# A change to a kernel

A Trainium2 kernel in raw Bass. Each change is traced through the code before it is run; then its result is given, and at the end why.

## The inputs

From the reference program:

~~~python
D_MODEL = 1024
BATCH = 1
SEQ = 1024
DEPTH = 1
POOL_WINDOWS = (2, 4, 8, 16)
N_POOL_GROUPS = len(POOL_WINDOWS)
POOL_WIDTH = D_MODEL
POOL_GROUP = POOL_WIDTH // N_POOL_GROUPS
HEAD_DIM = 64
N_Q_HEADS = D_MODEL // HEAD_DIM
N_KV_HEADS = 2
GQA_GROUP = N_Q_HEADS // N_KV_HEADS
WINDOW = 128
BLOCK = 128
ROPE_DIM = HEAD_DIM // 4
ROPE_THETA = 500000.0
Q_WIDTH = N_Q_HEADS * HEAD_DIM
KV_WIDTH = N_KV_HEADS * HEAD_DIM
D_FF = 2816
CONV_WIDTH = 3
EPS = 1e-6
IN_WIDTH = POOL_WIDTH + Q_WIDTH + 2 * KV_WIDTH + 2 * D_MODEL
DEPTH_2 = 2
CTX_LEN = 256
GRID_W = 64
Q_BLOCK = 128
ROPE_THETA_2 = 10000.0
NORM_EPS = 1e-6
N_MIXERS = 2
GQA_HEADS = 16
GQA_KV_HEADS = 4
GQA_GROUP_2 = GQA_HEADS // GQA_KV_HEADS
GQA_HEAD_DIM = 64
GQA_WIDTH = GQA_HEADS * GQA_HEAD_DIM
GQA_KV_WIDTH = GQA_KV_HEADS * GQA_HEAD_DIM
GQA_IN_COLS = 2 * GQA_KV_WIDTH + 2 * GQA_WIDTH
GQA_CTX_COLS = 2 * GQA_KV_WIDTH
MLA_HEADS = 16
MLA_NOPE = 64
MLA_ROPE = 32
MLA_V = 64
MLA_Q_LORA = 384
def setup_inputs(seed=0):
    out = dict(first_inputs(seed))
    for name, value in second_inputs(seed + 1).items():
        if name != "x":
            out[name + "_2"] = value
    return out
def setup_inputs(seed=0):
    import zlib
    import numpy as np
    out = dict(_drawn_inputs(seed))
    spreads = {}
    factors = {'b_gate': 2.956,
     'q_norm': 8.0,
     'k_norm': 8.0,
     'sinks': 8.0,
     'conv_b': 4.179,
     'ctx_2': 8.0,
     'c_ctx_2': 4.734,
     'l0_b_mod_2': 8.0,
     'l0_norm_2': 8.0,
     'l0_q_norm_2': 8.0,
     'l0_k_norm_2': 8.0,
     'l1_b_mod_2': 8.0,
     'l1_norm_2': 8.0,
     'l1_kv_a_norm_2': 8.0,
     'l1_q_a_norm_2': 8.0,
     'l1_w_q_b_2': 5.495,
     'l1_q_norm_2': 8.0,
     'l1_k_nope_norm_2': 8.0,
     'l1_k_rope_norm_2': 8.0}
    for name, (base, spread) in spreads.items():
        noise = np.random.default_rng([zlib.crc32(name.encode()), seed]).standard_normal(out[name].shape)
        drawn = base * np.exp(spread * noise) if base else spread * noise
        out[name] = __import__('jax').numpy.asarray(drawn.astype(out[name].dtype))
    for name, factor in factors.items():
        out[name] = (out[name] * factor).astype(out[name].dtype)
    return out
~~~

## The kernel

This version passes the check below. Parts that the changes do not touch are left out, as marked.

~~~python
from contextlib import ExitStack
import numpy as np
import concourse.bass as bass
from concourse import mybir
F32 = mybir.dt.float32
R32 = mybir.dt.float32r
I32 = mybir.dt.int32
ALU = mybir.AluOpType
ACT = mybir.ActivationFunctionType
AX = mybir.AxisListType
P = 128
D = 1024
KT = D // P
S = 1024
CTX = 256
N = S + CTX
C = 512
# ... lines 18 to 26 left out
CHUNKS_ALL = [(0, C), (C, C), (S, CTX)]
# ... lines 28 to 76 left out
def mixed_program(nc, A, out):
    ctx = ExitStack()
    with ctx:
        def sem(name):
            return ctx.enter_context(nc.semaphore(name))
# ... lines 82 to 100 left out
        blocks = base.sb("blocks", [P, P], R32)
        zero = base.sb("zero", [P, 1])
        PBX = ctx.enter_context(nc.psum_tensor("PBX", [P, 3 * C], F32))
        PB = [PBX[:, b * C:b * C + C] for b in range(3)]
        PMX = ctx.enter_context(nc.psum_tensor("PMX", [P, 3 * C], F32))
        PD = [ctx.enter_context(nc.psum_tensor(f"PD{b}", [P, C], F32)) for b in range(2)]
        BANK = [PB[0][:, :], PB[1][:, :], PB[2][:, :], PMX[:, 0:C], PMX[:, C:2 * C], PMX[:, 2 * C:3 * C]]
        SIDE = [PD[0][:, :], PD[1][:, :]]
        def vec(name, k=0, rows=P):
            at = VEC_AT[name] + k
            return VEC[0:rows, at:at + 1]
# ... lines 112 to 150 left out
        def split_panel(pool, st, s, pair, used, idx):
            pool.wait_ge(w_loaded[s], pair * 16 + 16)
# ... lines 153 to 157 left out
            pool.tensor_tensor(w_lo[s][:, 0:st.cols], w_stage[s][:, 0:st.cols],
                               w_hi[s][:, 0:st.cols].bitcast(F32), ALU.subtract).then_inc(w_split, 1)
        def split_hi(act, st, s, pair, used, idx, cols=None):
            cols = st.cols if cols is None else cols
            act.wait_ge(w_loaded[s], pair * 16 + 16)
# ... lines 163 to 165 left out
        def split_lo(dve, st, s, idx, cols=None):
            cols = st.cols if cols is None else cols
            dve.wait_ge(w_hi_done, idx + (st.p0 + 1))
            dve.tensor_tensor(w_lo[s][:, 0:cols], w_stage[s][:, 0:cols], w_hi[s][:, 0:cols].bitcast(F32),
                              ALU.subtract).then_inc(w_split, 1)
# ... lines 171 to 181 left out
        def split_stream(pool, st, norm=None):
# ... lines 183 to 199 left out
        def ring_sp(sp, st, beside=None):
# ... lines 201 to 218 left out
        def project(pe, st, chunks, HH, HL, banks, kt=KT, ready=None, beside=None, first=None, sums=None, tail=None):
# ... lines 220 to 281 left out
        def add_residual(dve, st, chunks, banks, gate=None, beside=None, to=None):
            U = 2 * len(chunks)
            dve.wait_ge(unit_evac, EVAC_CREDIT + st.u0)
            def body(i, last):
                for u in range(U):
# ... lines 287 to 290 left out
                    ps = BANK[u % banks][:, 0:n]
                    if gate is None:
                        dve.tensor_tensor(x, ps, x, ALU.add).then_inc(unit_evac, 1)
# ... lines 294 to 303 left out
        def setup_sp(sp):
            for k in range(KT):
                sp.dma_start(X0[:, k, 0:C], A["x"][:, k, 0:C]).then_inc(x_loaded[0], 16)
            sp.dma_start(VEC[:, :], A["vec"]).then_inc(vec_loaded, 16)
# ... lines 308 to 346 left out
        def mods_finish(dve, l):
# ... lines 348 to 353 left out
            dve.scalar_tensor_tensor(out=MOD_A[l][:, :, :], in0=MOD[:, 24 * l + 8:24 * l + 16, :], scalar=1.0,
                                     in1=g, op0=ALU.add, op1=ALU.mult).then_inc(mod_params, 1)
            dve.wait_ge(mod_params, l + 1)
        norm_sems = [sem(f"norm_{x}") for x in ("squares", "sum", "rsqrt", "scaled", "hi", "lo")]
        norms_before = [0, 0]
        class Norm:
            def __init__(self, name, scope, chunks, gain, shift, HH, HL, src, first=0, kt=KT, dim=D, ring=4):
# ... lines 361 to 366 left out
                self.sq, self.acc, self.rs, self.t, self.hi, self.lo = norm_sems
# ... lines 368 to 370 left out
            def act(self, act, loaded=None):
                kt = self.kt
                act.preload_act_table_set(LN_EXP)
                def square(ci, k):
# ... lines 375 to 378 left out
                    if j >= self.RING:
                        act.wait_ge(self.acc, self.j0 + j - self.RING + 1)
                    act.activation(self.SQ[j % self.RING][:, 0:n], self.src[:, self.first + k, o:o + n], ACT.Square)\
                       .then_inc(self.sq, 1)
                for k in range(kt):
                    square(0, k)
                for ci, (o, n) in enumerate(self.chunks):
# ... lines 386 to 388 left out
                    act.wait_ge(self.acc, self.j0 + (ci + 1) * kt)
                    if ci >= 2:
                        act.wait_ge(self.t, self.j0 + (ci - 1) * kt)
                    r = self.RS[ci % 2][:, 0:n]
                    act.activation(r, SIDE[ci % 2][:, 0:n], ACT.Ln, bias=EPS, scale=1.0 / self.dim).then_inc(self.rs, 1)
                    act.wait_ge(self.rs, 2 * (self.c0 + ci) + 1)
                    act.activation(r, r, ACT.Exp, scale=-0.5).then_inc(self.rs, 1)
                    for k in range(kt):
                        j = ci * kt + k
                        act.wait_ge(self.t, self.j0 + j + 1)
# ... lines 399 to 402 left out
            def pe(self, pe):
                for ci, (o, n) in enumerate(self.chunks):
                    if ci >= 2:
                        pe.wait_ge(self.rs, 2 * (self.c0 + ci) - 2)
                    elif ci == 0 and self.c0:
                        pe.wait_ge(self.rs, 2 * self.c0)
                    for k in range(self.kt):
                        j = ci * self.kt + k
                        pe.wait_ge(self.sq, self.j0 + j + 1)
                        pe.matmul(SIDE[ci % 2][:, 0:n], ones[:, :].bitcast(F32), self.SQ[j % self.RING][:, 0:n],
                                  start=(k == 0), stop=(k == self.kt - 1)).then_inc(self.acc, 1)
            def ready(self, pe):
                return lambda c, k: pe.wait_ge(self.lo, self.j0 + c * self.kt + k + 1)
            def dve(self, dve):
                for ci, (o, n) in enumerate(self.chunks):
                    dve.wait_ge(self.rs, 2 * (self.c0 + ci) + 2)
                    def low(k):
                        j = ci * self.kt + k
                        dve.wait_ge(self.hi, self.j0 + j + 1)
                        dve.scalar_tensor_tensor(out=self.HL[:, k, o:o + n], in0=self.T[j % 2][:, 0:n],
                                                 scalar=self.shift(k, ci), in1=self.HH[:, k, o:o + n].bitcast(F32),
                                                 op0=ALU.add, op1=ALU.subtract).then_inc(self.lo, 1)
                    for k in range(self.kt):
                        j = ci * self.kt + k
                        if j >= 2:
                            dve.wait_ge(self.lo, self.j0 + j - 1)
                        elif self.j0:
                            dve.wait_ge(self.lo, self.j0)
                        dve.scalar_tensor_tensor(out=self.T[j % 2][:, 0:n], in0=self.src[:, self.first + k, o:o + n],
                                                 scalar=self.gain(k, ci), in1=self.RS[ci % 2][:, 0:n],
                                                 op0=ALU.mult, op1=ALU.mult).then_inc(self.t, 1)
# ... lines 434 to 436 left out
        ahead_sems = [sem(f"ahead_{x}") for x in ("squares", "added", "sums", "rsqrt", "scaled", "hi", "lo")]
        ahead_before = [0, 0, 1]
        class NormAhead:
            def __init__(self, st, chunks, gain, shift, T):
# ... lines 441 to 444 left out
                self.sq, self.acc, self.sum, self.rs, self.t, self.hi, self.lo = ahead_sems
# ... lines 446 to 451 left out
            def act_squares(self, act):
                U, upp = 2 * self.nch, self.st.upp
                def square(i, u):
# ... lines 455 to 459 left out
                    act.activation(SQ[u % 2][:, 0:n], X[:, bass.ds(i * 2 + s, 1), o:o + n].rearrange("p o n -> p (o n)"),
                                   ACT.Square).then_inc(self.sq, 1)
# ... lines 462 to 474 left out
            def pool_add(self, pool, i, s, x):
# ... lines 476 to 478 left out
                pool.wait_ge(self.sq, i * U + (self.j0 + u + 1))
                pool.wait_ge(self.acc, i * U + (self.a0 + u + 1))
                pool.tensor_tensor(ACC[:, o:o + n], ACC[:, o:o + n], SQ[u % 2][:, 0:n], ALU.add).then_inc(self.acc, 1)
            def pe_sum(self, pe, c):
                o, n = self.chunks[c]
                if c == 2:
                    pe.wait_ge(self.rs, 2 * self.c0 + 2)
                pe.wait_ge(self.acc, self.a0 + 1 + (KT - 1) * self.nch + self.order.index(c) + 1)
                pe.matmul(SIDE[c % 2][:, 0:n], ones[:, :].bitcast(F32), ACC[:, o:o + n], start=True, stop=True).then_inc(self.sum, 1)
            def act_rsqrt(self, act, c):
# ... lines 489 to 491 left out
                act.activation(r, SIDE[c % 2][:, 0:n], ACT.Ln, bias=EPS, scale=1.0 / D).then_inc(self.rs, 1)
                act.wait_ge(self.rs, 2 * (self.c0 + c) + 1)
                act.activation(r, r, ACT.Exp, scale=-0.5).then_inc(self.rs, 1)
# ... lines 495 to 504 left out
            def ready(self, pe):
                return lambda c, k: pe.wait_ge(self.lo, self.j0 + c * KT + k + 1)
            def dve(self, dve):
                for c, (o, n) in enumerate(self.chunks):
                    dve.wait_ge(self.rs, 2 * (self.c0 + c) + 2)
                    def low(k):
                        j = self.j0 + c * KT + k
                        dve.wait_ge(self.hi, j + 1)
                        dve.scalar_tensor_tensor(out=self.HL[:, k, o:o + n], in0=self.T[k % 2][:, 0:n],
                                                 scalar=self.shift(k, c), in1=self.HH[:, k, o:o + n].bitcast(F32),
                                                 op0=ALU.add, op1=ALU.subtract).then_inc(self.lo, 1)
                    for k in range(KT):
# ... lines 517 to 519 left out
                        dve.scalar_tensor_tensor(out=self.T[k % 2][:, 0:n], in0=X[:, k, o:o + n], scalar=self.gain(k, c),
                                                 in1=ACC[:, o:o + n], op0=ALU.mult, op1=ALU.mult).then_inc(self.t, 1)
# ... lines 522 to 556 left out
        def pool_pe(pe):
            project(pe, STREAM["u"], CHUNKS_X, HH, HL, 4, ready=norm1.ready(pe), first="together")
            st = STREAM["pool"]
            for g in range(4):
# ... lines 561 to 563 left out
                for m in range(2):
                    for c, (o, n) in enumerate(CHUNKS_X):
                        u = g * 4 + m * 2 + c
                        unit_begin(pe, st.u0 + u, 4)
                        for k in range(2):
                            w = slice(k * 256 + m * P, k * 256 + m * P + P)
                            mm = split3(pe, BANK[u % 4], w_hi[s][:, w], w_lo[s][:, w],
                                        POOLH[:, 2 * g + k, o:o + n], POOLL[:, 2 * g + k, o:o + n], k == 0, k == 1)
                        mm.then_inc(units_done, 1)
        def pool_act(act):
            st, sp_ = STREAM["u"], STREAM["pool"]
            def mixed(u):
                act.wait_ge(units_done, sp_.u0 + u + 1)
                tile = u // 2
                act.activation(MIX[:, tile, (u % 2) * C:(u % 2) * C + C], BANK[u % 4], ACT.Copy,
                               scale=vec("pool_scale", tile)).then_inc(unit_evac, 1)
            for j in range(8):
                if j:
                    act.wait_ge(pool_res, j)
                for c in range(2):
                    u = 2 * j + c
                    act.wait_ge(units_done, st.u0 + u + 1)
                    act.activation(UP[:, PAD + c * C:PAD + c * C + C], BANK[u % 4], ACT.Copy).then_inc(unit_evac, 1)
# ... lines 587 to 596 left out
        def pool_dve(dve):
# ... lines 598 to 602 left out
            for j in range(8):
# ... lines 604 to 614 left out
                dve.tensor_tensor(src[:, PAD:2 * PAD], src[:, PAD:2 * PAD], CORR[:, g * PAD:(g + 1) * PAD], ALU.mult)\
# ... lines 616 to 619 left out
                dve.scalar_tensor_tensor(out=res[:, PAD:], in0=src[:, PAD:], scalar=1.0 / WINDOWS[g], in1=UP[:, PAD:],
                                         op0=ALU.mult, op1=ALU.subtract).then_inc(pool_res, 1)
                dve.wait_ge(pool_hi, j + 1)
                dve.tensor_tensor(POOLL[:, j, :], res[:, PAD:], POOLH[:, j, :].bitcast(F32), ALU.subtract)\
                   .then_inc(pool_lo, 1)
                dve.wait_ge(pool_lo, j + 1)
        class HeadBuffers:
            def __init__(self, name, scope):
                def two(what, dt=F32):
                    return [scope.sb(f"{name}_{what}{b}", [P, C], dt) for b in range(2)]
                self.ZG, self.SQ, self.RS = two("zg"), two("sq"), two("rs")
                self.QH, self.QL = two("qh", R32), two("ql", R32)
                self.ZS, self.T1 = scope.sb(f"{name}_zs", [P, C]), scope.sb(f"{name}_t1", [P, C])
        head_sems = [sem(f"heads_{x}") for x in ("squares", "mean", "rsqrt", "link", "split", "stored0", "stored1")]
        heads_before = [0, 0]
        class Heads:
            def __init__(self, units, bufs, rows, dim, gain, sums, tables, mask, evacuated=None):
                self.evacuated = unit_evac if evacuated is None else evacuated
                self.b, self.rows, self.dim, self.gain, self.sums = bufs, rows, dim, gain, sums
                self.tables, self.mask = tables, mask
                self.links = 6 if tables else 2
                (self.sq, self.mean, self.rs, self.link, self.split, *self.stored) = head_sems
                self.j0, self.l0 = heads_before
                heads_before[0] += units
                heads_before[1] += units * self.links
            def act_raw(self, act, j, b, ps, n):
                act.wait_ge(self.split, j + (self.j0 + 1))
# ... lines 647 to 652 stand in the diff
                act.activation(r, SIDE[b][0:self.rows, 0:n], ACT.Ln, bias=EPS, scale=1.0 / self.dim).then_inc(self.rs, 1)
                act.wait_ge(self.rs, j * 2 + (2 * self.j0 + 1))
                act.activation(r, r, ACT.Exp, scale=-0.5).then_inc(self.rs, 1)
            def dve_finish(self, dve, evac, j, b, o, n, pair):
                r, B = self.rows, self.b
                zg, zs, t1 = B.ZG[b][0:r, 0:n], B.ZS[0:r, 0:n], B.T1[0:r, 0:n]
                step = [0]
                def link(ins):
                    step[0] += 1
                    ins.then_inc(self.link, 1)
                    dve.wait_ge(self.link, j * self.links + (self.l0 + step[0]))
                dve.wait_ge(self.evacuated, evac)
                dve.wait_ge(self.split, j + (self.j0 + 2))
                if self.tables:
                    cos, sin = self.tables
                    dve.tensor_tensor(t1, zg, cos[0:r, o:o + n], ALU.mult).then_inc(self.link, 1)
                    step[0] += 1
                    link(dve.stream_shuffle(zs, zg, self.mask))
                    link(dve.tensor_tensor(zs, zs, sin[0:r, o:o + n], ALU.mult))
                    link(dve.tensor_tensor(t1, t1, zs, ALU.add))
                dve.wait_ge(self.rs, j * 2 + (2 * self.j0 + 2))
                link(dve.tensor_tensor(t1, t1 if self.tables else zg, B.RS[b][0:r, 0:n], ALU.mult))
                dve.wait_ge(self.stored[b], pair * 32 + (16 * self.j0 + 32))
                link(dve.tensor_copy(B.QH[b][0:r, 0:n], t1))
                dve.tensor_tensor(B.QL[b][0:r, 0:n], t1, B.QH[b][0:r, 0:n].bitcast(F32), ALU.subtract)\
                   .then_inc(self.split, 1)
            def pe_mean(self, pe, j, b, n):
                pe.wait_ge(self.sq, j + (self.j0 + 1))
                r = self.rows
                pe.matmul(SIDE[b][0:r, 0:n], self.sums.bitcast(F32), self.b.SQ[b][0:r, 0:n], start=True, stop=True)\
                  .then_inc(self.mean, 1)
            def begin(self, dve):
                if self.j0:
                    return
                dve.sem_inc(self.split, 2)
                for b in range(2):
                    dve.sem_inc(self.stored[b], 32)
            def sp_store(self, sp, j, b, dst_hi, dst_lo, rows, n):
                sp.wait_ge(self.split, j + (self.j0 + 3))
                sp.dma_start(dst_hi, self.b.QH[b][rows, 0:n].bitcast(F32)).then_inc(self.stored[b], 16)
                sp.dma_start(dst_lo, self.b.QL[b][rows, 0:n].bitcast(F32)).then_inc(self.stored[b], 16)
        def body_units(st, chunks, per_panel=1):
            return [(s, m, c, o, n) for s in range(2) for m in range(per_panel) for c, (o, n) in enumerate(chunks)]
        def lagged(eng, st, U, begin, finish, finish_first=False, after=None):
# ... lines 697 to 708 left out
        def heads_act(act, hd, st, chunks, banks, per_panel=1):
# ... lines 710 to 712 left out
            def begin(i, u):
                n = units[u][4]
                act.wait_ge(units_done, i * U + (st.u0 + u + 1))
                hd.act_raw(act, i * U + u, u % 2, BANK[u % banks][0:hd.rows, 0:n], n)
            lagged(act, st, U, begin, lambda i, u: hd.act_scale(act, i * U + u, u % 2, units[u][4]), finish_first=True,
                   after=lambda i, last, s: next_hi(act, st, i, last, s))
        def heads_dve(dve, hd, st, chunks, per_panel=1):
# ... lines 720 to 722 left out
            def body(i, last):
                for u in range(U):
                    if (u + 1) % (U // 2) == 0:
                        next_lo(dve, st, i, last, 2 * u // U)
                    hd.dve_finish(dve, i * U + (EVAC_CREDIT + st.u0 + u + 1), i * U + u, u % 2, units[u][3], units[u][4],
                                  i * (U // 2) + u // 2)
            pairs(dve, st.panels // 2, body)
        def heads_pe(pe, hd, st, chunks, banks, HH, HL, kt=KT, per_panel=1, width=P, ready=None):
            units = body_units(st, chunks, per_panel)
            U = len(units)
            def products(i, u):
# ... lines 734 to 737 left out
                ps = BANK[u % banks][0:width, 0:n]
# ... lines 739 to 746 left out
        def heads_sp(sp, hd, st, chunks, stores, per_panel=1):
            units = body_units(st, chunks, per_panel)
            U = len(units)
            def body(i, last):
                load_next(sp, st, i, last)
                for u, (s, m, c, o, n) in enumerate(units):
                    rows, hi, lo = stores(i, s, m, o, n)
# ... lines 754 to 756 left out
            for b in range(2):
                sp.wait_ge(hd.stored[b], 32 + 16 * (hd.j0 + total))
        class Values:
            def __init__(self, name, scope, width):
# ... lines 761 to 763 left out
                self.hi, self.stored = sem(f"{name}_hi"), [sem(f"{name}_stored{b}") for b in range(2)]
            def units(self, tiles, panels):
                return [(s, t) for s in range(panels) for t in range(tiles)]
            def pe(self, pe, st, first, panels, tiles, u_first, HH, HL, kt, banks):
                for j, (s, t) in enumerate(self.units(tiles, panels)):
# ... lines 769 to 772 left out
                    ps = BANK[(u_first + j) % banks][:, 0:self.width]
# ... lines 774 to 779 left out
            def act(self, act, st, panels, tiles, u_first, banks):
                for j, _ in enumerate(self.units(tiles, panels)):
                    act.wait_ge(units_done, st.u0 + u_first + j + 1)
                    if j >= 2:
                        act.wait_ge(self.stored[j % 2], 32 * (j // 2))
                    act.activation(self.VH[j % 2][:, :], BANK[(u_first + j) % banks][:, 0:self.width], ACT.Copy).then_inc(self.hi, 1)
            def dve(self, dve, st, panels, tiles, u_first, banks):
                for j, _ in enumerate(self.units(tiles, panels)):
                    dve.wait_ge(self.hi, j + 1)
                    dve.tensor_tensor(self.VL[j % 2][:, :], BANK[(u_first + j) % banks][:, 0:self.width],
                                      self.VH[j % 2][:, :].bitcast(F32), ALU.subtract).then_inc(unit_evac, 1)
            def sp(self, sp, st, panels, tiles, u_first):
                for j, (s, t) in enumerate(self.units(tiles, panels)):
                    sp.wait_ge(unit_evac, EVAC_CREDIT + st.u0 + u_first + j + 1)
                    for d, v in ((vh_d, self.VH), (vl_d, self.VL)):
                        sp.dma_start(d[t, :, s * self.width:(s + 1) * self.width], v[j % 2][:, :].bitcast(F32))\
                          .then_inc(self.stored[j % 2], 16)
                n = tiles * panels
                for b in range(2):
                    sp.wait_ge(self.stored[b], 32 * ((n + 1 - b) // 2))
        q1 = Scope()
        hb1 = HeadBuffers("heads1", q1)
# ... lines 802 to 809 left out
        def rope1_dve(dve):
            count = [0]
            def link(ins):
# ... lines 813 to 834 left out
        def rope1_sign(dve):
            dve.wait_ge(rope_sin, 2)
            dve.tensor_scalar(SIN1[:, :], SIN1[:, :], vec("sin_sign"), None, ALU.mult).then_inc(rope_link, 1)
# ... lines 838 to 848 left out
        def kv1_sp(sp):
# ... lines 850 to 854 left out
            for b in range(2):
                sp.wait_ge(heads_k1.stored[b], 32 + 16 * (heads_k1.j0 + 2))
# ... lines 857 to 884 left out
        B = P
# ... lines 886 to 917 left out
        SQ = [x_scope.sb(f"norm_sq{b}", [P, C], side="right") for b in range(2)]
# ... lines 919 to 943 left out
        def swa_sp(sp):
# ... lines 945 to 966 left out
            def load_panel(j):
                nxt, idx = (GATES, j) if j < GATES.panels else (GATES.next, j - GATES.panels)
                sp.wait_ge(w_split, SPLIT_CREDIT + GATES.p0 + j - 1)
                sp.dma_start(w_stage[j % 2][:, :], panel_src(nxt, idx)).then_inc(w_loaded[j % 2], 16)
# ... lines 971 to 1091 left out
        def swa_act(act):
            act.preload_act_table_set(LN_EXP)
            sc = 64 ** -0.5
            def gate(m):
# ... lines 1096 to 1099 left out
                act.activation(z, z, ACT.Exp, scale=-1.0).then_inc(a1["gate_link"], 1)
# ... lines 1101 to 1105 left out
                act.activation(dst, z, ACT.Exp, scale=-1.0).then_inc(a1["gate"], 1)
            def row(K):
# ... lines 1108 to 1115 left out
                act.activation(swa_Q2[q][64:65, :, t * B:(t + 1) * B], bc[64:65], ACT.Copy).then_inc(a1["link"], 1)
                es = swa_ES[(K // 2) % 4][64:128, K % 2]
                for h in range(2):
                    at = VEC_AT["sinks"] + 2 * p + h
                    act.activation(es[:, h, :], bc[64:128, h, :], ACT.Exp, scale=sc, bias=VEC[64:128, at:at + 1])\
                       .then_inc(a1["row"] if h else a1["link"], 1)
            def probs(K):
# ... lines 1123 to 1127 left out
                act.activation(swa_PF[K % 2][:, :, 0:m], s, ACT.Exp, scale=sc).then_inc(a1["exp"], 1)
# ... lines 1129 to 1132 left out
            def rden(f):
# ... lines 1134 to 1138 left out
                act.activation(swa_RD[0:64], swa_RD[0:64], ACT.Exp, scale=-1.0).then_inc(a1["rden"], 1)
# ... lines 1140 to 1159 left out
        def swa_pool(pool):
# ... lines 1161 to 1165 left out
            def panel_lo(j):
                pool.wait_ge(w_hi_done, GATES.p0 + j + 1)
                pool.tensor_tensor(w_lo[j % 2][:, :], w_stage[j % 2][:, :], w_hi[j % 2][:, :].bitcast(F32),
                                   ALU.subtract).then_inc(w_split, 1)
# ... lines 1170 to 1174 left out
            for K in range(STEPS):
# ... lines 1176 to 1180 left out
                pool.tensor_tensor(swa_PL[K % 4][:, :, 0:m], swa_PF[K % 2][:, :, 0:m],
                                   swa_PH[K % 4][:, :, 0:m].bitcast(F32), ALU.subtract).then_inc(a1["lo"], 1)
# ... lines 1183 to 1370 left out
        def ffn_act(act):
            act.wait_ge(conv_pad, 2)
            for g, (f0, nf) in enumerate(FFN_GROUPS):
                st = STREAM[f"up{g}"]
                act.wait_ge(unit_evac, EVAC_CREDIT + st.u0)
                with act.Fori(0, nf) as i:
                    for u in range(4):
# ... lines 1378 to 1381 left out
                        act.activation(CU[s][:, 2 + c * C:2 + c * C + C], BANK[u], ACT.Copy).then_inc(unit_evac, 1)
# ... lines 1383 to 1386 left out
        def ffn_dve(dve):
# ... lines 1388 to 1391 left out
            for g, (f0, nf) in enumerate(FFN_GROUPS):
                st = STREAM[f"up{g}"]
                with dve.Fori(0, nf) as i:
                    for s in range(2):
# ... lines 1396 to 1401 left out
                        dve.tensor_scalar(y, CU[s][:, 2:2 + S], w(2), VEC[:, bass.ds(i + (VEC_AT["conv_b"] + col), 1)],
                                          ALU.mult, ALU.add).then_inc(conv_step, 1)
                        for j in (1, 0):
                            dve.wait_ge(conv_step, i * 6 + (6 * f0 + CR_CONV + 3 * s + 2 - j))
                            dve.scalar_tensor_tensor(out=y, in0=CU[s][:, j:j + S], scalar=w(j), in1=y,
                                                     op0=ALU.mult, op1=ALU.add).then_inc(conv_step, 1)
# ... lines 1408 to 1410 left out
                    dve.tensor_tensor(h, CY[0][:, :], CY[1][:, :], ALU.mult).then_inc(hidden, 1)
                    dve.wait_ge(hidden, i * 3 + (3 * f0 + CR_HID + 1))
                    dve.tensor_tensor(CY[1][:, :], CY[0][:, :], CY[1][:, :], ALU.mult).then_inc(hidden, 1)
                    dve.wait_ge(hidden, i * 3 + (3 * f0 + CR_HID + 2))
                    dve.tensor_tensor(l, CY[1][:, :], h.bitcast(F32), ALU.subtract).then_inc(hidden, 1)
# ... lines 1416 to 1420 left out
        class SiluGates:
# ... lines 1422 to 1434 left out
            def act(self, act):
                if not self.before:
                    for u in range(self.U):
                        act.sem_inc(self.stored[u], 16)
                with act.Fori(0, self.st.panels // 2) as i:
                    for u in range(self.U):
                        n = self.chunks[u % len(self.chunks)][1]
                        act.wait_ge(units_done, i * self.U + (self.st.u0 + u + 1))
                        act.wait_ge(self.stored[u], i * 16 + (self.before + 16))
                        act.activation(self.G[u][:, 0:n], BANK[u % self.banks][:, 0:n], ACT.Silu).then_inc(unit_evac, 1)
            def sp(self, sp):
                def body(i, last):
                    load_next(sp, self.st, i, last)
                    for u in range(self.U):
# ... lines 1449 to 1451 left out
                        sp.dma_start(gate_d[bass.ds(i * 2 + (self.st.first + s), 1), :, o:o + n].rearrange("o p n -> (o p) n"),
                                     self.G[u][:, 0:n]).then_inc(self.stored[u], 16)
                pairs(sp, self.st.panels // 2, body)
                for u in range(self.U):
                    sp.wait_ge(self.stored[u], self.before + 16 * (self.st.panels // 2 + 1))
# ... lines 1457 to 1462 left out
        class Attention:
# ... lines 1464 to 1579 left out
            def pe(self, pe):
# ... lines 1581 to 1586 left out
                def maxima(i, q, c, t, tile, first_of_head, head, MX=PMX, free=CR_R):
# ... lines 1588 to 1591 left out
                    pe.wait_ge(self.red, i * (2 * self.NT) + (tile + free))
# ... lines 1593 to 1646 left out
            def act(self, act):
# ... lines 1648 to 1666 left out
                def rden(i, k):
# ... lines 1668 to 1674 left out
                    act.activation(self.RD[:, 0:n], self.RD[:, 0:n], ACT.Exp, scale=-1.0).then_inc(self.rden, 1)
# ... lines 1676 to 1682 left out
            def low(self, eng, i, k):
                n = self.chunks[self.steps[k][1]][1]
                eng.wait_ge(self.hi, i * self.SB + (k + 1))
                eng.tensor_tensor(self.PL[k % 4][:, 0:n], self.PF[k % 4][:, 0:n], self.PH[k % 4][:, 0:n].bitcast(F32),
                                  ALU.subtract).then_inc(self.lo_dve if self.dve_lo(k) else self.lo_pool, 1)
# ... lines 1688 to 1694 left out
            def dve(self, dve):
# ... lines 1696 to 1712 left out
                def final(i, k):
# ... lines 1714 to 1724 left out
                    dve.tensor_tensor(m, self.T[h, 0:n], self.G[h, o:o + n], ALU.mult).then_inc(self.fin, 1)
# ... lines 1726 to 1783 left out
        NT = N // P
# ... lines 1785 to 1787 left out
        def l0v_pe(pe):
            st = STREAM["l0_v"]
            pe.wait_ge(unit_evac, EVAC_CREDIT + st.u0)
            for group in (range(0, 3), range(3, 6), range(6, NT)):
                for half in range(2):
                    if group[0] == 0:
                        pe.wait_ge(w_split, SPLIT_CREDIT + st.p0 + half + 1)
                    for t in group:
# ... lines 1796 to 1798 left out
                        for k in range(4 * half, 4 * half + 4):
                            w = slice(k % 4 * 256, k % 4 * 256 + 256)
                            mm = split3(pe, BANK[t % 4][:, 0:256], LH[:, k, tok], LL[:, k, tok], w_hi[half][:, w],
# ... lines 1802 to 1804 left out
        def l0v_act(act):
            values0.act(act, STREAM["l0_v"], 1, NT, 0, 4)
        def l0v_dve(dve):
            values0.dve(dve, STREAM["l0_v"], 1, NT, 0, 4)
# ... lines 1809 to 1811 left out
        gqa = Attention("gqa", tmp, CHUNKS_ALL, (range(NT), range(NT), range(S // P, NT)), 64 ** -0.5, "gqa", MIX0, gqa_first)
# ... lines 1813 to 1832 left out
        def l0out_dve(dve):
# ... lines 1834 to 1840 left out
            add_residual(dve, STREAM["l0_out"], CHUNKS_ALL, 3, gate=l0_gate, beside=beside)
# ... lines 1842 to 1855 left out
        l1norm = NormAhead(STREAM["l0_out"], CHUNKS_ALL, *modulated(1),
# ... lines 1857 to 1865 left out
        tables1_loaded, kr_link, kr_stored = sem("tables1_loaded"), sem("kr_link"), sem("kr_stored")
        kr_sq, kr_sum, kr_rs = sem("kr_squares"), sem("kr_sum"), sem("kr_rsqrt")
        raw = Scope()
        RAW = raw.sb("lora_raw", [P, 5, N])
        no_shift = lambda k, c: zero[:, :]
        tmp = Scope()
        norm_qa = Norm("norm_qa", tmp, CHUNKS_X, lambda k, c: vec("l1_qa_gain", k), no_shift, QAH, QAL, RAW, 0, 3, 3 * P, 2)
        tmp.close()
        tmp = Scope()
        norm_kv = Norm("norm_kv", tmp, CHUNKS_ALL, lambda k, c: vec("l1_kv_gain", k), no_shift, KVH, KVL, RAW, 3, 2, 2 * P, 2)
        tmp.close()
# ... lines 1877 to 1885 stand in the diff
        VH = [tmp2.sb(f"l1v_hi{b}", [P, C], R32) for b in range(V_RING)]
        VL = [tmp2.sb(f"l1v_lo{b}", [P, C], R32) for b in range(V_RING)]
        v_stored = [sem(f"l1v_stored{b}") for b in range(V_RING)]
        tmp2.close()
        kva.close()
        early1 = Scope()
        mla_first = head_buffers("mla", early1, 0, "mla", S, "right")
        G1 = [tmp.sb(f"l1_gate{c}", [P, C]) for c in range(2)]
        g1_stored = [sem(f"l1_gate_stored{c}") for c in range(2)]
        tmp.close()
        lora.close()
        def load_panel(sp, st, idx):
            if idx >= st.panels:
                st, idx = st.next, idx - st.panels
            if st is None:
                return
            s = idx % 2
            cols = 576 if st.name == "l1_qg" and s == 0 else st.cols
            sp.wait_ge(w_split, SPLIT_CREDIT + st.p0 + idx - 1)
            sp.dma_start(w_stage[s][:, 0:cols], panel_src(st, idx)[:, 0:cols]).then_inc(w_loaded[s], 16)
# ... lines 1906 to 1910 left out
        def split_rest(pool, s, cols, idx):
            pool.wait_ge(w_hi_done, idx)
            pool.tensor_tensor(w_lo[s][:, 0:cols], w_stage[s][:, 0:cols], w_hi[s][:, 0:cols].bitcast(F32), ALU.subtract)\
                .then_inc(w_split, 1)
        def l1_pool(pool):
# ... lines 1916 to 1924 left out
            panel(knv, 2, 1024, v_done, 10)
            panel(knv, 3, 1024, kn_done, 12)
            panel(qg, 0, 576, v_done, 20)
            panel(qg, 1, 1024, kn_done, 24)
# ... lines 1929 to 1935 left out
        def l1a_sp(sp):
            st = STREAM["l1_a"]
            load_panel(sp, st, 2)
            load_panel(sp, st, 3)
            sp.wait_ge(x_parked, 16 * KT)
            sp.wait_ge(l1norm.t, l1norm.j0 + 3 * KT)
            for t in range(2):
                sp.dma_start(TAB1[t][:, :], A["tables"][2 + t, :, :]).then_inc(tables1_loaded, 16)
            for idx in range(4, 8):
                load_panel(sp, st, idx)
        L1A_UNITS = [(s, c) for s in range(6) for c in range(2 if s < 3 else 3)]
        def l1a_pe(pe):
            st = STREAM["l1_a"]
            def product(u, k):
                s, c = L1A_UNITS[u]
                o, n = CHUNKS_ALL[c]
                w = slice(k * P, (k + 1) * P)
                return split3(pe, BANK[u % 6][:, 0:n], w_hi[s % 2][:, w], w_lo[s % 2][:, w], EH[:, k, o:o + n], EL[:, k, o:o + n],
# ... lines 1954 to 1979 left out
        def l1a_act(act):
            st = STREAM["l1_a"]
            def evac(u):
                s, c = L1A_UNITS[u]
                o, n = CHUNKS_ALL[c]
                act.wait_ge(units_done, st.u0 + ((1, 3, 2, 4)[u] if u < 4 else u + 1))
                to = RAW[:, s, o:o + n] if s < 5 else KRAW[:, o:o + n]
                act.activation(to, BANK[u % 6][:, 0:n], ACT.Copy).then_inc(unit_evac, 1)
# ... lines 1988 to 1995 left out
            norm_kv.act(act)
            for u in range(12, 15):
                evac(u)
            act.wait_ge(unit_evac, EVAC_CREDIT + st.u0 + 15)
            act.wait_ge(l1norm.lo, l1norm.j0 + 3 * KT)
            act.activation(KRY[:, :], KRAW[:, :], ACT.Square).then_inc(kr_sq, 1)
        def l1a_dve(dve):
            dve.wait_ge(x_parked, 16 * KT)
# ... lines 2004 to 2009 stand in the diff
            def value(j):
                h, t = divmod(j, NT)
                if t == 0:
                    pe.wait_ge(w_split, SPLIT_CREDIT + st.p0 + 2 * h + 1)
                if h == 0 and t % 4 == 0:
                    pe.wait_ge(norm_kv.lo, norm_kv.j0 + 2 * (t // 4 + 1))
                if j == 0:
                    pe.wait_ge(unit_evac, EVAC_CREDIT + STREAM["l1_a"].u0 + 12)
                if j >= 3:
                    pe.wait_ge(v_evac, j - 2)
                tok = slice(t * P, (t + 1) * P)
                for k in range(2):
                    w = slice(k * C, (k + 1) * C)
                    mm = split3(pe, BANK[3 + j % 3], KVH[:, k, tok], KVL[:, k, tok], w_hi[0][:, w], w_lo[0][:, w], k == 0, k == 1)
                mm.then_inc(v_done, 1)
            def key(j):
                h, x = divmod(j, 12)
                m, c = divmod(x, 3)
                o, n = CHUNKS_ALL[c]
                if x == 0:
                    pe.wait_ge(w_split, SPLIT_CREDIT + st.p0 + 2 * h + 2)
# ... lines 2031 to 2037 stand in the diff
                                KVH[:, k, o:o + n], KVL[:, k, o:o + n], k == 0, k == 1)
# ... lines 2039 to 2044 stand in the diff
            pe.wait_ge(norm_kv.rs, 2 * (norm_kv.c0 + 3))
            pe.wait_ge(unit_evac, EVAC_CREDIT + STREAM["l1_a"].u0 + 15)
            for c, (o, n) in enumerate(CHUNKS_ALL):
# ... lines 2048 to 2058 stand in the diff
            act.preload_act_table_set(LN_EXP)
            def value(j):
                act.wait_ge(v_done, j + 1)
                if j >= V_RING:
                    act.wait_ge(v_stored[j % V_RING], 32 * (j // V_RING))
                act.activation(VH[j % V_RING][:, :], BANK[3 + j % 3], ACT.Copy).then_inc(v_hi, 1)
# ... lines 2065 to 2072 stand in the diff
            for c, (o, n) in enumerate(CHUNKS_ALL):
                act.wait_ge(kr_sum, c + 1)
                act.activation(KRZ[:, o:o + n], KR_SUM[c][:, 0:n], ACT.Ln, bias=EPS, scale=1.0 / P).then_inc(kr_rs, 1)
            for c, (o, n) in enumerate(CHUNKS_ALL):
                act.wait_ge(kr_rs, c + 1)
# ... lines 2078 to 2110 stand in the diff
            if 1 <= step <= 6:
                dve.wait_ge(kr_link, step)
            if step == 0:
                dve.scalar_tensor_tensor(out=y, in0=KRAW[r, :], scalar=VEC[r, VEC_AT["l1_kr_gain"]:VEC_AT["l1_kr_gain"] + 1],
                                         in1=z, op0=ALU.mult, op1=ALU.mult).then_inc(kr_link, 1)
            elif step == 1:
                dve.stream_shuffle(z, y, MASK_MLA).then_inc(kr_link, 1)
            elif step == 2:
                dve.tensor_tensor(z, z, TAB1[1][r, :], ALU.mult).then_inc(kr_link, 1)
            elif step == 3:
                dve.tensor_tensor(y, y, TAB1[0][r, :], ALU.mult).then_inc(kr_link, 1)
            elif step == 4:
                dve.tensor_tensor(y, y, z, ALU.add).then_inc(kr_link, 1)
            elif step == 5:
                dve.tensor_copy(h, y).then_inc(kr_link, 1)
            elif step == 6:
                dve.tensor_tensor(KRL[r, :].bitcast(R32), y, h.bitcast(F32), ALU.subtract).then_inc(kr_link, 1)
        def knv_sp(sp):
            st = STREAM["l1_knv"]
            def value(j):
                h, t = divmod(j, NT)
                sp.wait_ge(v_evac, j + 1)
                for d, v in ((vh_d, VH), (vl_d, VL)):
                    sp.dma_start(d[t, :, h * C:(h + 1) * C], v[j % V_RING][:, :].bitcast(F32)).then_inc(v_stored[j % V_RING], 16)
            def key(j):
                h, x = divmod(j, 12)
                m, c = divmod(x, 3)
                o, n = CHUNKS_ALL[c]
                r = slice(h * 512 + m * P, h * 512 + m * P + P)
                heads_kn.sp_store(sp, j, j % 2, kh_d[r, o:o + n], kl_d[r, o:o + n], slice(0, P), n)
            load_panel(sp, st, 2)
            load_panel(sp, st, 3)
# ... lines 2143 to 2154 stand in the diff
                    sp.dma_start(krh_d, KRH[64:96, :].bitcast(F32)).then_inc(kr_stored, 16)
                    sp.dma_start(krl_d, KRL[64:96, :]).then_inc(kr_stored, 16)
            sp.wait_ge(kr_stored, 32)
            for b in range(V_RING):
                sp.wait_ge(v_stored[b], 32 * (2 * NT // V_RING))
            for b in range(2):
                sp.wait_ge(heads_kn.stored[b], 32 + 16 * (heads_kn.j0 + 24))
        def qg_sp(sp):
            st = STREAM["l1_qg"]
            mla.load_kv(sp, 0, 0)
            mla.const_sp(sp, 0)
            def body(i, last):
                if last:
                    for b in range(2):
                        sp.wait_ge(heads_ql.stored[b], 64 + 16 * heads_ql.j0)
                    mla.load_q(sp, 0, 0)
                for s in range(2):
                    if last:
                        load_panel(sp, st.next, s)
# ... lines 2174 to 2181 left out
                    heads_ql.sp_store(sp, i * 4 + u, u % 2, rows_of(qh_d, at, 96, o, n), rows_of(ql_d, at, 96, o, n),
                                      slice(0, 96), n)
                for c, (o, n) in enumerate(CHUNKS_X):
                    sp.wait_ge(unit_evac, i * 6 + (EVAC_CREDIT + st.u0 + 4 + c + 1))
                    sp.dma_start(gate_d[bass.ds(i, 1), :, o:o + n].rearrange("o p n -> (o p) n"), G1[c][:, :])\
                      .then_inc(g1_stored[c], 16)
            pairs(sp, 8, body)
            for b in range(2):
                sp.wait_ge(heads_ql.stored[b], 32 + 16 * (heads_ql.j0 + 32))
# ... lines 2191 to 2197 stand in the diff
                def head(u):
                    m, c = divmod(u, 2)
                    o, n = CHUNKS_X[c]
                    if u == 0:
                        pe.wait_ge(w_split, i * 2 + (SPLIT_CREDIT + st.p0 + 1))
                    unit_begin(pe, i * 6 + (st.u0 + u), 6)
                    for k in range(3):
                        at = m * 288 + k * 96
                        mm = split3(pe, BANK[u][0:96, 0:n], w_hi[0][:, at:at + 96], w_lo[0][:, at:at + 96],
                                    QAH[:, k, o:o + n], QAL[:, k, o:o + n], k == 0, k == 2)
                    mm.then_inc(units_done, 1)
                def gate(first, last_):
                    for x in range(first, last_):
# ... lines 2211 to 2217 left out
                        mm = split3(pe, BANK[4 + c], w_hi[1][:, w], w_lo[1][:, w], EH[:, k, o:o + n], EL[:, k, o:o + n],
# ... lines 2219 to 2249 left out
        def qg_act(act):
# ... lines 2251 to 2253 left out
            def body(i, last):
                act.preload_act_table_set(LN_EXP)
                for u in range(4):
                    act.wait_ge(units_done, i * 6 + (st.u0 + ((1, 2, 3, 4) if last else (1, 2, 3, 5))[u]))
                    heads_ql.act_raw(act, i * 4 + u, u % 2, BANK[u][0:96, :], C)
# ... lines 2259 to 2261 left out
                for c in range(2):
                    act.wait_ge(units_done, i * 6 + (st.u0 + ((5, 6) if last else (4, 6))[c]))
                    act.wait_ge(g1_stored[c], i * 16 + 16)
                    act.activation(G1[c][:, :], BANK[4 + c], ACT.Silu).then_inc(unit_evac, 1)
# ... lines 2266 to 2553 left out
def _layout(a):
# ... lines 2555 to 2577 left out
    l0, l1 = a["l0_w_in_2"], a["l1_w_in_2"]
# ... lines 2579 to 2621 left out
~~~

## The check

Each version is built for the chip and then run in the instruction-level simulator with its race detector on. The run must end, and the outputs must be finite and agree with the reference within bounds. A version can fail by a data race, a semaphore race, a deadlock, NaN or inf, wrong values, a read of memory that it has not written, or a refusal by the build. The simulator fills memory that was never written with NaN and refuses most reads of bytes that still belong to an earlier tile.

## Change 1, to the kernel above

~~~diff
--- before.py
+++ after.py
@@ -647,6 +647,25 @@
                 r = self.rows
                 act.activation(self.b.SQ[b][0:r, 0:n], ps, ACT.Square).then_inc(self.sq, 1)
                 act.activation(self.b.ZG[b][0:r, 0:n], ps, ACT.Copy, scale=self.gain).then_inc(self.evacuated, 1)
+            def scaled(self, j):
+                return self.l0 + 2 * j + 1
+            def act_square(self, act, j, b, ps, n):
+                if j < 2:
+                    act.wait_ge(self.split, j + (self.j0 + 1))
+                act.activation(self.b.SQ[b][0:self.rows, 0:n], ps, ACT.Square).then_inc(self.sq, 1)
+            def dve_scale_split(self, dve, ps, j, b, n, pair):
+                r, B = self.rows, self.b
+                t1 = B.T1[0:r, 0:n]
+                dve.wait_ge(self.split, j + (self.j0 + 2))
+                dve.wait_ge(self.rs, j * 2 + (2 * self.j0 + 2))
+                dve.scalar_tensor_tensor(out=t1, in0=ps, scalar=self.gain, in1=B.RS[b][0:r, 0:n], op0=ALU.mult, op1=ALU.mult)\
+                   .then_inc(self.link, 1)
+                dve.wait_ge(self.link, self.scaled(j))
+                dve.wait_ge(self.stored[b], pair * 32 + (16 * self.j0 + 32))
+                dve.tensor_copy(B.QH[b][0:r, 0:n], t1).then_inc(self.link, 1)
+                dve.wait_ge(self.link, self.scaled(j) + 1)
+                dve.tensor_tensor(B.QL[b][0:r, 0:n], t1, B.QH[b][0:r, 0:n].bitcast(F32), ALU.subtract)\
+                   .then_inc(self.split, 1)
             def act_scale(self, act, j, b, n):
                 act.wait_ge(self.mean, j + (self.j0 + 1))
                 r = self.b.RS[b][0:self.rows, 0:n]
@@ -1877,9 +1896,9 @@
         raw.close()
         MASK_MLA = [r ^ 8 for r in range(32)]
         tmp = Scope()
-        kn_done, kn_evac, v_done, v_hi, v_evac = [sem(f"l1_{x}") for x in ("kn_done", "kn_evac", "v_done", "v_hi", "v_evac")]
+        kn_done, v_done, v_hi, v_evac = [sem(f"l1_{x}") for x in ("kn_done", "v_done", "v_hi", "v_evac")]
         hb1 = HeadBuffers("heads_l1", tmp)
-        heads_kn = Heads(24, hb1, P, 64, vec("l1_kn_gain"), blocks[:, :], None, None, kn_evac)
+        heads_kn = Heads(24, hb1, P, 64, vec("l1_kn_gain"), blocks[:, :], None, None)
         heads_ql = Heads(32, hb1, 96, 96, vec("l1_q_gain", rows=96), ones[0:96, 0:96], TAB1, MASK_MLA)
         tmp2 = Scope()
         V_RING = 4
@@ -2004,6 +2023,10 @@
             norm_qa.dve(dve)
             norm_kv.dve(dve)
         KR_SUM = [SIDE[0], SIDE[1], BANK[0]]
+        VALUES_BESIDE = {x: (x + 8,) for x in range(2, 10)}
+        VALUES_BESIDE[11] = (18, 19)
+        def values_beside(x):
+            return VALUES_BESIDE[x] if x in VALUES_BESIDE else ()
         def knv_pe(pe):
             st = STREAM["l1_knv"]
             means = heads_kn.pe_mean
@@ -2031,7 +2054,7 @@
                 if j == 0:
                     pe.wait_ge(kr_rs, 6)
                 if j >= 3:
-                    pe.wait_ge(kn_evac, j - 2)
+                    pe.wait_ge(heads_kn.link, heads_kn.scaled(j - 3))
                 for k in range(2):
                     at = m * 2 * P + k * P
                     mm = split3(pe, BANK[j % 3][:, 0:n], w_hi[1][:, at:at + P], w_lo[1][:, at:at + P],
@@ -2039,6 +2062,8 @@
                 mm.then_inc(kn_done, 1)
                 if j:
                     means(pe, j - 1, (j - 1) % 2, CHUNKS_ALL[(j - 1) % 3][1])
+                for v in values_beside(j):
+                    value(v)
             for j in range(3):
                 value(j)
             pe.wait_ge(kr_sq, 1)
@@ -2048,11 +2073,7 @@
                 pe.matmul(KR_SUM[c][:, 0:n], ones[:, :].bitcast(F32), KRY[:, o:o + n], start=True, stop=True).then_inc(kr_sum, 1)
             for j in range(3, NT):
                 value(j)
-            for x in range(12):
-                key(x)
-                if x < NT:
-                    value(NT + x)
-            for x in range(12, 24):
+            for x in range(24):
                 key(x)
             means(pe, 23, 1, CTX)
         def knv_act(act):
@@ -2065,8 +2086,10 @@
             def key(j):
                 n = CHUNKS_ALL[j % 3][1]
                 act.wait_ge(kn_done, j + 1)
-                heads_kn.act_raw(act, j, j % 2, BANK[j % 3][:, 0:n], n)
+                heads_kn.act_square(act, j, j % 2, BANK[j % 3][:, 0:n], n)
             def scale(j):
+                if j >= 2:
+                    act.wait_ge(heads_kn.link, heads_kn.scaled(j - 2))
                 heads_kn.act_scale(act, j, j % 2, CHUNKS_ALL[j % 3][1])
             for j in range(3):
                 value(j)
@@ -2078,33 +2101,34 @@
                 act.activation(KRZ[:, o:o + n], KRZ[:, o:o + n], ACT.Exp, scale=-0.5).then_inc(kr_rs, 1)
             for j in range(3, NT):
                 value(j)
-            for x in range(12):
+            for x in range(24):
                 key(x)
-                if x < NT:
-                    value(NT + x)
-                scale(x)
-            for x in range(12, 24):
-                key(x)
-                scale(x)
+                if x:
+                    scale(x - 1)
+                for v in values_beside(x):
+                    value(v)
+            scale(23)
         def knv_dve(dve):
             def value(j):
                 dve.wait_ge(v_hi, j + 1)
                 dve.tensor_tensor(VL[j % V_RING][:, :], BANK[3 + j % 3], VH[j % V_RING][:, :].bitcast(F32), ALU.subtract)\
                    .then_inc(v_evac, 1)
             def key(j):
-                o, n = CHUNKS_ALL[j % 3]
-                heads_kn.dve_finish(dve, j + 1, j, j % 2, o, n, j // 2)
+                n = CHUNKS_ALL[j % 3][1]
+                heads_kn.dve_scale_split(dve, BANK[j % 3][:, 0:n], j, j % 2, n, j // 2)
             for j in range(NT):
                 value(j)
-            for x in range(12):
-                if x < NT:
-                    value(NT + x)
-                key(x)
-            dve.wait_ge(tables1_loaded, 32)
-            dve.wait_ge(kr_rs, 6)
-            for x in range(12, 24):
-                rotate_kr(dve, x - 12)
-                key(x)
+            for x in range(24):
+                if x:
+                    key(x - 1)
+                for v in values_beside(x):
+                    value(v)
+                if x == 11:
+                    dve.wait_ge(tables1_loaded, 32)
+                    dve.wait_ge(kr_rs, 6)
+                if x > 11:
+                    rotate_kr(dve, x - 12)
+            key(23)
         def rotate_kr(dve, step):
             r = slice(64, 96)
             y, z, h = KRY[r, :], KRZ[r, :], KRH[r, :]
@@ -2143,12 +2167,10 @@
             for j in range(NT):
                 value(j)
             load_panel(sp, st, 4)
-            for x in range(12):
-                if x < NT:
-                    value(NT + x)
-                key(x)
             load_panel(sp, st, 5)
-            for x in range(12, 24):
+            for x in range(24):
+                for v in values_beside(x):
+                    value(v)
                 key(x)
                 if x == 18:
                     sp.wait_ge(kr_link, 7)
@@ -2191,7 +2213,7 @@
                 sp.wait_ge(g1_stored[b], 16 * 9)
         def qg_pe(pe):
             st = STREAM["l1_qg"]
-            pe.wait_ge(kn_evac, 24)
+            pe.wait_ge(heads_kn.link, heads_kn.scaled(23))
             pe.wait_ge(v_evac, 2 * NT)
             pe.wait_ge(norm_qa.lo, norm_qa.j0 + 6)
             def body(i, last):
~~~

### Trace

1. Hunks in order.
- Heads: adds `scaled`, `act_square` (writes SQ, incs sq) and `dve_scale_split` (PSUM and RS to T1, QH, QL; incs link, link, split).
- Semaphores: `kn_evac` goes; `heads_kn` takes the default evacuated.
- `VALUES_BESIDE`: 2..9 give 10..17, 11 gives 18, 19.
- knv_pe: the bank gate becomes `link >= scaled(j-3)`; values are issued inside `key`; one loop of 24.
- knv_act: Square only; `scale` lags one unit and waits on link.
- knv_dve: `key` lags one unit; `rotate_kr` follows for x > 11.
- knv_sp: the first 12-key loop goes, leaving `load_panel(sp, st, 4)`, `load_panel(sp, st, 5)`, then a loop of 24.
- qg_pe: waits `scaled(23)` instead of `kn_evac` 24.

2. Link counts. `links` is 2 without tables. `dve_scale_split` incs link twice: unit 0 reaches l0+1 (= scaled(0)) then l0+2; unit 23 reaches l0+47 (= scaled(23)) then l0+48. The reservation is 24*2 = 48, so `heads_ql` starts where expected. sq, mean, rs and split keep their per-unit counts.

3. Is T1 overwritten early? Unit j waits `split >= j + j0 + 2`. With the credit of 2, that means units 0..j-1 have finished the QL subtract, T1's last reader. T1 to QH is gated by `scaled(j)`, QH to QL by `scaled(j)+1`. Each same-engine read after write has its semaphore wait, one of the cures that the Trainium skill's page on VectorE gives.

4. Can Square of unit 2 overwrite SQ[0] while mean 0 reads it? ACT order is key(0), key(1), scale(0), key(2). scale(0) waits `mean >= j0+1`, so the matmul has completed. SIDE[0] for mean 2: PE waits sq 3, and that Square is issued after ACT waited on the rs count of Ln 0. RS[0]: scale(2) waits `scaled(0)`, the DVE's last read of it. Units 0 and 1 keep the split wait.

5. PSUM banks. ACT Square and the DVE multiply both read BANK[j%3]. The DVE waits rs 2j+2, which follows mean j, which follows sq j+1, so the accesses are separated. PE key(3) waits scaled(0), after both readers. The new DVE operation has one PSUM tensor and one SBUF tensor, fp32 SBUF output: legal. qg_pe's scaled(23) covers BANK[2], the last one read.

6. Values. 10..17 at x = 2..9 and 18, 19 at x = 11 make all of 10..19, in the same order on PE, ACT, DVE and SP. Value 10 waits `w_split` at credit+p0+3, panel 2, whose pool call has `v_done, 10`; values 0..9 precede the keys. Value 18 needs VH[2]: `v_stored[2] >= 128`, the stores of 2, 6, 10, 14, none of them later than value 18. The order of values alone holds no cycle.

7. Panels on SP. `load_panel` waits `w_split >= SPLIT_CREDIT + st.p0 + idx - 1`. For 4 it is credit+p0+3: panels 0..2 split, reachable after value 9. For 5 it is credit+p0+4: panel 3 split as well. PE key(12) waits the same number: `SPLIT_CREDIT + st.p0 + 2 * h + 2` with h = 1.

8. When does panel 3's split happen? The pool calls `panel(knv, 3, 1024, kn_done, 12)`. The body of `panel` is left out, but its arguments name the gate, and the slot demands it: panel 3 goes to w_hi[1] and w_lo[1], which keys 0..11 read as `w_hi[1][:, at:at + P]`. So w_split reaches credit+p0+4 only after kn_done 12.

9. What can run while SP sits in `load_panel(sp, st, 5)`? SP has not issued any key store; these come in the loop below it. Previously the stores of keys 0..11 preceded that load.
- DVE unit 0 waits `stored[0] >= 16*j0+32`: met by earlier stores and the credit. Unit 1 likewise on stored[1].
- DVE unit 2, pair 1, incs link to scaled(2), then waits `stored[0] >= 32 + 16*j0 + 32`. The missing 32 come from `sp_store` of unit 0, behind the blocked load.
- DVE is in-order, so units 3 onward never run; scaled(3) never arrives.
- PE key(5) passes on scaled(2); key(6) needs scaled(3) and waits. kn_done can reach at most 6, below 12.

10. Does another path free it? Stores of QH are issued only by knv_sp through `heads_kn.sp_store`; the stored credit is given only in `begin`. Values do not help: kn_done is raised only by key matmuls. The cycle is SP load 5, panel 3 split, kn_done 12, PE key 6, DVE unit 3, stored[0] after unit 0, SP. It closes on every schedule.

11. Remaining places. The `rotate_kr` steps at x = 12..23 wait kr_link of the previous step. Step 6 runs at x = 18, and SP waits `kr_link` 7 at x = 18 after key 18's store, so that placement is sound. `heads_ql` begins with split at j0+1, unit 22 of kn finished, so SQ, ZG and RS are free.

12. Weighing. The rewritten arithmetic, ring reuse and bank gates close. The fault is the merged SP loop, which leaves the load of panel 5 ahead of all key stores. It is certain and no earlier fault was found, so the forecast is a deadlock in the knv phase, with PE stopped at key 6 and DVE at unit 2.

Verdict before the run: it deadlocks (chance of passing: 3 in 100).

### Result

The version deadlocked.

~~~text
DeadlockException: Deadlock detected!
simulate(): machine quiescent with 46 timeline(s) still parked — deadlock:
  core 0 I-10416: parked on SemWait { wait: SyncWait { sync_type: semaphore, id: 146, ant_name: Some("heads_stored0"), wait_mode: sem_ge_imm, wait_value: Some(832), wait_reg: None }, receive_overhead_ns: 7 }
  core 0 I-1325: parked on SemWait { wait: SyncWait { sync_type: semaphore, id: 103, ant_name: Some("w_split"), wait_mode: sem_ge_imm, wait_value: Some(162), wait_reg: None }, receive_overhead_ns: 0 }
  core 0 I-20532: parked on SemWait { wait: SyncWait { sync_type: semaphore, id: 144, ant_name: Some("heads_link"), wait_mode: sem_ge_imm, wait_value: Some(295), wait_reg: None }, receive_overhead_ns: 29 }
[cut]
~~~

## Trying a fix

Step 9 found this fault: `heads_stored0` 832 is unit 2's store wait, `heads_link` 295 is `scaled(3)`, needed by PE key 6, and `w_split` 162 is likely the panel 3 count. The printed list is cut. The repair must issue key stores 0..11 before `load_panel(sp, st, 5)`.

~~~diff
--- before.py
+++ after.py
@@ -2168,9 +2168,10 @@
                 value(j)
             load_panel(sp, st, 4)
-            load_panel(sp, st, 5)
             for x in range(24):
                 for v in values_beside(x):
                     value(v)
                 key(x)
+                if x == 11:
+                    load_panel(sp, st, 5)
                 if x == 18:
                     sp.wait_ge(kr_link, 7)
~~~

Stores of keys 0..11 now precede the load, so DVE can pass its `stored` waits and PE can reach `kn_done` 12, which likely releases panel 3's split. Key store 11 needs mean 11, issued after key 12, but key 12 needs that split, not the load of panel 5. Values 18 and 19 are also stored earlier. The remaining risk is a race or value fault in the lagged units, hidden until now; their rings and counts appear to close. Chance of passing: 88 in 100.

The patched version passed the check.

The run confirms that the moved load cures the cycle; the patched version was not run on a chip. "The repair must issue key stores 0..11" overstates it: key 11 needs `scaled(8)`, hence unit 7 finished and stores 0..5, so a load after key 5's store would likely serve. The patch gives up such an earlier load: store 11 comes after the split. The panel 3 gate is a guess at the left-out `panel` body.

## Why change 1 failed

The rule comes from the code: a queue must not wait for something that needs its own later instructions. In the kernel before the change, SP stored the first twelve keys before `load_panel(sp, st, 5)`, and that protected the order. A chip would hang too (not run): the Trainium skill's page on debugging hangs lists unsatisfiable semaphore waits as a cause.

The trace in hindsight. The forecast was right, and by the true cause. Step 9 decided it, with step 8 supplying the link from panel 3's split to kn_done 12. The patched version, which moves only that load, passed, so the check found no second fault behind it.

Step 8 rested on the left-out body of `panel`; the parked `w_split` wait fits its reading.

Step 11 is false in "steps at x = 12..23 wait kr_link of the previous step": `if 1 <= step <= 6` makes that x = 13 to 18. Step 0 has no such wait, and steps 7 to 11 match no branch. Its conclusion on x = 18 stands.

To carry over. When loops that interleave stores with panel loads are merged, take each load left ahead of the loop and follow its wait back through split, matmul and evacuation, to see whether it needs a store that the same queue issues later.
